# A change to a kernel

A Trainium2 kernel in Tile. Each change is traced through the code before it is run; then its result is given, and at the end why.

## The inputs

From the reference program:

~~~python
D_MODEL = 1024
BATCH = 1
SEQ = 1024
DEPTH = 2
GRID_W = 64
CTX_LEN = 256
N_MIXERS = 4
MIX_CONV = 0
MIX_POOL = 1
MIX_MLA = 2
MIX_CHUNK = 3
BRANCH = D_MODEL
EPS = 1e-6
CONV_WIDTH = 31
POOL_WINDOWS = (2, 4, 8, 16)
POOL_GROUP = BRANCH // len(POOL_WINDOWS)
MLA_HEADS = D_MODEL // 128
MLA_NOPE = 128
MLA_ROPE = 64
MLA_V = 128
MLA_Q_RANK = 3 * D_MODEL // 8
MLA_KV_RANK = D_MODEL // 4
MLA_KVC = MLA_KV_RANK + MLA_ROPE
MLA_SCALE = (MLA_NOPE + MLA_ROPE) ** -0.5
ROPE_THETA = 10000.0
Q_BLOCK = 128
CHUNK = 128
CHUNK_GROUPS = 8
CHUNK_GC = BRANCH // CHUNK_GROUPS
kernel_name = 'hybrid_interleaved_diffusion_block'
_drawn_inputs = setup_inputs
def setup_inputs(seed: int = 0) -> dict:
    key = jax.random.key(seed)
    ks = iter(jax.random.split(key, 40))
    def nrm(shape, s):
        return jax.random.normal(next(ks), shape, jnp.float32) * s
    nA, nB, nC, nD = (_n_layers_of(k) for k in range(N_MIXERS))
    D, E = D_MODEL, BRANCH
    HQK = MLA_HEADS * (MLA_NOPE + MLA_ROPE)
    HKV = MLA_HEADS * (MLA_NOPE + MLA_V)
    HV = MLA_HEADS * MLA_V
    return {
        'x': nrm((BATCH, SEQ, D), 1.0),
        'c': nrm((BATCH, D), 1.0),
        'ctx': nrm((BATCH, CTX_LEN, D), 1.0),
        'c_ctx': nrm((D,), 1.0),
        'norm_g': 1.0 + nrm((DEPTH, D), 0.05),
        'w_mod': nrm((DEPTH, D, 3 * D), 0.5 * D ** -0.5),
        'b_mod': nrm((DEPTH, 3 * D), 0.01),
        'cv_w_in': nrm((nA, D, 3 * E), D ** -0.5),
        'cv_dw': nrm((nA, CONV_WIDTH, E), CONV_WIDTH ** -0.5),
        'cv_db': nrm((nA, E), 0.01),
        'cv_ln_g': 1.0 + nrm((nA, E), 0.05),
        'cv_ln_b': nrm((nA, E), 0.01),
        'cv_w_out': nrm((nA, E, D), E ** -0.5),
        'pl_w_in': nrm((nB, D, 2 * E), D ** -0.5),
        'pl_w_grp': nrm((nB, len(POOL_WINDOWS), POOL_GROUP, POOL_GROUP), POOL_GROUP ** -0.5),
        'pl_scale': 1.0 + nrm((nB, E), 0.05),
        'pl_w_out': nrm((nB, E, D), E ** -0.5),
        'ml_w_in': nrm((nC, D, MLA_KVC + MLA_Q_RANK + HV), D ** -0.5),
        'ml_q_norm': 1.0 + nrm((nC, MLA_Q_RANK), 0.05),
        'ml_kv_norm': 1.0 + nrm((nC, MLA_KV_RANK), 0.05),
        'ml_w_uq': nrm((nC, MLA_Q_RANK, HQK), MLA_Q_RANK ** -0.5),
        'ml_w_ukv': nrm((nC, MLA_KV_RANK, HKV), MLA_KV_RANK ** -0.5),
        'ml_nope_norm': 1.0 + nrm((nC, 2, MLA_NOPE), 0.05),
        'ml_rope_norm': 1.0 + nrm((nC, 2, MLA_ROPE), 0.05),
        'ml_w_out': nrm((nC, HV, D), HV ** -0.5),
        'ch_w_in': nrm((nD, D, 3 * E), D ** -0.5),
        'ch_ln_g': 1.0 + nrm((nD, E), 0.05),
        'ch_ln_b': nrm((nD, E), 0.01),
        'ch_w_s': nrm((nD, CHUNK_GROUPS, CHUNK, CHUNK), CHUNK ** -0.5),
        'ch_b_s': 1.0 + nrm((nD, CHUNK, CHUNK_GROUPS), 0.05),
        'ch_w_out': nrm((nD, E, D), E ** -0.5),
    }
def setup_inputs(seed=0):
    import zlib
    import numpy as np
    out = dict(_drawn_inputs(seed))
    spreads = {}
    factors = {'norm_g': 3.738,
     'b_mod': 6.801,
     'cv_db': 8.0,
     'cv_ln_g': 8.0,
     'cv_ln_b': 33.185,
     'pl_scale': 6.262}
    for name, (base, spread) in spreads.items():
        noise = np.random.default_rng([zlib.crc32(name.encode()), seed]).standard_normal(out[name].shape)
        drawn = base * np.exp(spread * noise) if base else spread * noise
        out[name] = jnp.asarray(drawn.astype(out[name].dtype))
    for name, factor in factors.items():
        out[name] = (out[name] * factor).astype(out[name].dtype)
    return out
~~~

## The kernel

This version passes the check below.

~~~python
from contextlib import ExitStack, contextmanager
from itertools import islice
import concourse.bass as bass
import concourse.tile as tile
from concourse import mybir
from concourse.masks import make_identity
from concourse._compat import with_exitstack
F32 = mybir.dt.float32
F32R = mybir.dt.float32r
AF = mybir.ActivationFunctionType
ALU = mybir.AluOpType
P = 128
D = 1024
L = 1024
KT = 8
HW = 512
TAPS = 31
MID = TAPS // 2
EPS = 1e-6
PAD = 8
FIRST = 4
POOL_CT = ((1, 3, 5), (1, 3, 5, 6, 7))
PAIRS = ((0, 2), (1, 3), (4, 6), (5, 7))
CORD = [ct for p in PAIRS for ct in p]
FILL = (4, 6, 5, 7)
EARLY = 12
MIX_AT = 4
ZORD = ((0, 1, 2, 3, 4, 6, 5, 7), (0, 1, 2, 3, 5, 6, 7, 4))
ZDVE = (2, 1)
HOLD = (4, 4, 4, 4)
GAPS = (2, 3, 1, 3)
LAST = 2
MID_OUT = 6
WE = (0, 1, 0, 1)
WP = 0
TAIL = 8
NA = HW - TAIL
NB = L - NA
V_C, V_G0, V_G1, V_DB, V_LG, V_LB, V_PS, V_BM, V_DW = 0, 1, 2, 3, 4, 5, 6, 7, 13
NV = V_DW + TAPS
AFTER = mybir.DependencyInfo(mybir.DependencyClass.NoSync, mybir.DependencyReason.DATA)
CONVS = [
    [(0, 0), (0, 1), (0, 2), (0, 3), (0, 4)],
    [(0, 5)],
    [(0, 6)],
    [(0, 7)],
    [(1, 0), (1, 1), (1, 2), (1, 3), (1, 4), (1, 5), (1, 6), (1, 7)],
]
@with_exitstack
def hybrid_kernel(ctx, tc, xT, vecs, wm, cv_first, cv_w, cv_wo, pl_w, pl_grp, pl_wo, out):
    nc = tc.nc
    const = ctx.enter_context(tc.tile_pool(name="const", bufs=1))
    S = ctx.enter_context(tc.tile_pool(name="sb", bufs=1))
    PS = ctx.enter_context(tc.tile_pool(name="ps", bufs=1, space=bass.MemoryType.PSUM))
    DR = ctx.enter_context(tc.tile_pool(name="dr", bufs=1, space=bass.MemoryType.DRAM))
    RINGS = {"w": 4, "raw": 4, "sg": 2, "sq": 2, "pr": 2, "vs": 1}
    WIDTH = {"E": 2 * NB, "Z": 2 * (NB + 2 * PAD), "sg": NB + 2 * PAD, "pr": NB}
    LATER = 1 << 20
    tc.cur_priority = 4 * LATER
    pending = []
    @contextmanager
    def priority(shift):
        base = tc.cur_priority
        tc.cur_priority = base + shift
        yield
        tc.cur_priority = base
    def step(n=1):
        for _ in range(n):
            if pending and next(pending[0], None) is None:
                pending.pop(0)
    def unit(tag, name, dt=F32, cols=1024):
        width = WIDTH.get(tag[0], 1024)
        return S.tile([P, width], dt, tag=tag, name=name, bufs=RINGS.get(tag, 1))[:, :cols]
    def half(tag, name, dt=F32, cols=HW):
        return S.tile([P, WIDTH.get(tag, HW)], dt, tag=tag, name=name, bufs=RINGS[tag])[:, :cols]
    def raw(name):
        return unit("raw", name)
    def bank(tag, name):
        return PS.tile([P, HW], F32, tag=tag, name=name, bufs={"mm": 5, "ax": 1, "cv": 2}[tag])
    def mmps(name):
        return bank("mm", name)
    def axps(name):
        return bank("ax", name)
    def hs(h):
        return slice(h * HW, (h + 1) * HW)
    def bl(j):
        return slice(j * P, (j + 1) * P)
    def packed(tags, name):
        res = []
        for j, tag in enumerate(tags):
            u = unit(tag, f"{name}{j}")
            res += [u[:, hs(0)], u[:, hs(1)]]
        return res
    def pair(region, i, name):
        return unit(f"{region}{i}", name + "h", F32R), unit(f"{region}{i + 1}", name + "l", F32R)
    VT = const.tile([P, KT, NV], F32, name="VT")
    nc.sync.dma_start(out=VT, in_=vecs)
    ident = const.tile([P, P], F32, name="ident")
    make_identity(nc, ident)
    ones = const.tile([P, P], F32, name="ones")
    nc.gpsimd.memset(ones, 1.0)
    onesd = const.tile([P, P], F32, name="onesd")
    nc.gpsimd.memset(onesd, 1.0 / D)
    mhalf = const.tile([P, 8], F32, name="mhalf")
    nc.gpsimd.memset(mhalf, -0.5)
    edge, ecol, n_edge = {}, const.tile([P, 32], F32, name="ecol"), 0
    for w in (2, 4, 8, 16):
        lo = n_edge
        for t in range(w // 2):
            nc.gpsimd.memset(ecol[:, n_edge : n_edge + 1], w / (t + w // 2))
            n_edge += 1
        mid = n_edge
        for t in range(L - w // 2 + 1, L):
            nc.gpsimd.memset(ecol[:, n_edge : n_edge + 1], w / (L - t + w // 2))
            n_edge += 1
        edge[w] = (lo, mid, n_edge)
    def vcol(ct, i):
        return VT[:, ct, i : i + 1]
    s_c = const.tile([P, KT], F32, name="s_c")
    nc.scalar.activation(s_c, VT[:, :, V_C], AF.Sigmoid)
    nc.vector.tensor_tensor(out=s_c, in0=s_c, in1=VT[:, :, V_C], op=ALU.mult)
    bsc = const.tile([P, 2, KT], F32, name="bsc")
    for i in range(2):
        nc.vector.tensor_scalar(bsc[:, i, :], VT[:, :, V_BM + 3 * i + 1], 1.0, None, ALU.add)
    def hi_part(hi, src, add=None):
        if add is None:
            return nc.scalar.copy(hi, src)
        return nc.scalar.activation(hi, src, AF.Identity, bias=add)
    def lo_part(hi, lo, src, add=None, eng=nc.vector):
        if add is None:
            return eng.tensor_tensor(out=lo, in0=src, in1=hi.bitcast(F32), op=ALU.subtract)
        return nc.vector.scalar_tensor_tensor(
            out=lo, in0=src, scalar=add, in1=hi.bitcast(F32), op0=ALU.add, op1=ALU.subtract
        )
    def split_to(hi, lo, src, add=None, eng=nc.vector):
        hi_part(hi, src, add)
        lo_part(hi, lo, src, add, eng)
        return hi, lo
    ordered = tc.keep_in_program_order
    @contextmanager
    def behind(instructions):
        with ExitStack() as stack:
            for i in instructions:
                stack.enter_context(tc.issue_after(i.ins))
            yield
    split_done = [None]
    def load_next(out, in_):
        ordered(nc.sync.dma_start(out=out, in_=in_))
    def load_split(src, name, slots=None, load=nc.sync.dma_start, eng=nc.vector):
        r = raw(name)
        load(out=r, in_=src)
        u = pair(*slots, name) if slots else (unit("w", name + "h", F32R), unit("w", name + "l", F32R))
        hi_part(u[0], r)
        split_done[0] = lo_part(*u, r, eng=eng)
        return u
    def mm3(ps, w, r, first, last):
        nc.tensor.matmul(ps, w[0], r[0], start=first, stop=False)
        nc.tensor.matmul(ps, w[0], r[1], start=False, stop=False)
        nc.tensor.matmul(ps, w[1], r[0], start=False, stop=last)
    def cut(pair, sl):
        return pair[0][:, sl], pair[1][:, sl]
    def gemm(ps, w, r, after=(), start=KT // 2):
        for kt in range(KT):
            with behind(after if kt >= start else ()):
                mm3(ps, cut(w, bl(kt)), r[kt], kt == 0, kt == KT - 1)
    def diagonals(dg, cols):
        return nc.vector.tensor_tensor(
            out=dg.rearrange("p (j q) -> p j q", j=4),
            in0=ident.unsqueeze(1).broadcast_to((P, 4, P)),
            in1=cols.unsqueeze(2).broadcast_to((P, 4, P)),
            op=ALU.mult,
        )
    spread_done = [None]
    def rstd_rows(total, name, fill=None):
        vp = axps(f"vp{name}")
        with priority(-LATER):
            for j in range(4):
                nc.tensor.matmul(vp[:, j : j + 1], total[:, bl(j)], ones[:, 0:1], start=True, stop=True)
        ve = S.tile([P, 4], F32, tag="ve", name=f"ve{name}", bufs=2)
        scaled = nc.vector.tensor_scalar(ve, vp[:, 0:4], 1.0 / D, EPS, ALU.mult, ALU.add)
        rs = S.tile([P, 4], F32, tag="vr", name=f"vr{name}", bufs=2)
        nc.gpsimd.tensor_tensor(out=rs, in0=ve, in1=mhalf[:, 0:4], op=ALU.pow)
        rb = axps(f"rb{name}")
        dg = half("sq", f"dg{name}")
        with priority(-LATER):
            spread = diagonals(dg, rs)
            done = nc.tensor.matmul(rb, ones, dg, start=True, stop=True)
        if fill is not None:
            fill(GAPS[2], scaled)
            fill(GAPS[3], spread)
        spread_done[0] = spread
        return rb, done
    def squares(xs, name, eng):
        total = half("vs", f"va{name}")
        def add(i):
            if i == 0:
                nc.scalar.activation(total, xs[i], AF.Square)
                return None
            sq = half("sq", f"sq{name}{i}")
            nc.scalar.activation(sq, xs[i], AF.Square)
            return eng.tensor_tensor(out=total, in0=total, in1=sq, op=ALU.add)
        return total, add
    def dot(w, out, eng):
        if eng is nc.vector:
            eng.scalar_tensor_tensor(
                out=w, in0=w, scalar=1.0, in1=s_row, op0=ALU.mult, op1=ALU.mult, accum_out=out
            )
        else:
            eng.tensor_tensor(out=w, in0=w, in1=s_row, op=ALU.mult)
            nc.scalar.activation(w, w, AF.Copy, accum_out=out)
    def gemv(layer, part, res, eng, after=()):
        for kt in range(KT):
            w = raw(f"wm{layer}{part}{kt}")
            nc.sync.dma_start(out=w, in_=wm[layer, part, kt])
            with behind(after):
                dot(w, res[:, kt : kt + 1], eng)
            if kt < KT - 1:
                yield True
        add = bsc[:, layer, :] if part == 1 else VT[:, :, V_BM + 3 * layer + part]
        nc.vector.tensor_tensor(out=res, in0=res, in1=add, op=ALU.add)
        if part == 1:
            nc.vector.tensor_tensor(out=res, in0=res, in1=VT[:, :, V_G0 + layer], op=ALU.mult)
    xs = [None, None]
    def load_x(h):
        xs[h] = packed([f"{'FZ'[h]}{j}" for j in range(4)], f"x{h}")
        for kt in range(KT):
            load_next(xs[h][kt], xT[bl(kt), hs(h)])
    def norm_x(h):
        total, add = squares(xs[h], f"x{h}", (nc.vector, nc.gpsimd)[h])
        for kt in range(KT):
            last = add(kt)
        return last, rstd_rows(total, f"x{h}")[0]
    a0 = const.tile([P, KT], F32, name="a0")
    sh0 = const.tile([P, KT], F32, name="sh0")
    s_row = const.tile([P, D], F32, name="s_row")
    for h in range(2):
        ps = mmps(f"ps_s{h}")
        dg = half("pr", f"dgs{h}")
        diagonals(dg, s_c[:, 4 * h : 4 * h + 4])
        nc.tensor.matmul(ps, ones, dg, start=True, stop=True)
        nc.scalar.copy(s_row[:, hs(h)], ps)
    def mod_block(kt):
        dots = []
        for part in range(2):
            w = unit("w" if part else "raw", f"wmb{kt}{part}")
            load_next(w, wm[0, part, kt])
            dots.append(S.tile([P, 1], F32, tag=f"dot{part}", name=f"dot{kt}{part}", bufs=2))
            dot(w, dots[part], (nc.gpsimd, nc.vector)[part])
        nc.vector.tensor_tensor(out=sh0[:, kt : kt + 1], in0=dots[0], in1=vcol(kt, V_BM), op=ALU.add)
        nc.vector.tensor_scalar(
            a0[:, kt : kt + 1], dots[1], bsc[:, 0, kt : kt + 1], vcol(kt, V_G0), ALU.add, ALU.mult
        )
    hT = [[None] * KT, [None] * KT]
    hTu, hi_done, h_done = {}, [], []
    def modulate(h, kt):
        x, a, sh = xs[h][kt], a0[:, kt : kt + 1], sh0[:, kt : kt + 1]
        if kt % 2 == 0:
            hTu[h] = pair("EF"[h], kt, f"h{h}{kt}")
        hT[h][kt] = cut(hTu[h], hs(kt % 2))
        if h == 0:
            with behind(h_done[-1:]):
                nc.vector.scalar_tensor_tensor(out=x, in0=x, scalar=a, in1=rbs[0], op0=ALU.mult, op1=ALU.mult)
            hi_done.append(hi_part(hT[h][kt][0], x, sh))
            h_done.append(lo_part(*hT[h][kt], x, sh))
        else:
            (nc.vector, nc.gpsimd)[kt % 2].tensor_tensor(out=x, in0=x, in1=rbs[1], op=ALU.mult)
            nc.scalar.activation(x, x, AF.Identity, scale=a, bias=sh)
            split_to(*hT[h][kt], x)
    ys = [None] * KT
    def gate_ab(ct, h, pa, pb):
        if ys[ct] is None:
            ys[ct] = unit(f"Y{ct}", f"y{ct}")
        sg = half("sg", f"sig{ct}{h}")
        return [
            nc.scalar.activation(sg, pb, AF.Sigmoid),
            nc.vector.tensor_tensor(out=ys[ct][:, hs(h)], in0=pa, in1=sg, op=ALU.mult),
        ]
    load_x(0)
    with priority(-LATER):
        x_done, rb = norm_x(0)
    rbs = [rb, None]
    rb_kept = half("pr", "rbs0")
    nc.scalar.copy(rb_kept[:, :HW], rb)
    w0 = []
    fronts = [(n, ct) for ct in range(FIRST) for n in (1, 0)][:-1]
    pf = {f: bank("cv" if i < 2 else "mm", f"pf{f[0]}{f[1]}") for i, f in enumerate(fronts)}
    def wfirst(kt, n, ct):
        return cut(w0[kt], slice((n * FIRST + ct) * P, (n * FIRST + ct + 1) * P))
    for kt in range(KT):
        with behind([x_done] + hi_done[:1] if kt == 1 else [x_done]):
            mod_block(kt)
            w0.append(
                load_split(
                    cv_first[kt],
                    f"w0{kt}",
                    ("Q", 2 * kt) if kt < 4 else ("Y", 2 * kt - 4) if kt < 7 else None,
                    load_next,
                )
            )
        modulate(0, kt)
        rbs[0] = rb_kept[:, :HW]
        if kt < KT - LAST:
            for (n, ct), ps in pf.items():
                mm3(ps, wfirst(kt, n, ct), hT[0][kt], kt == 0, False)
        if kt == 3:
            load_x(1)
        if kt == 5:
            _, rb = norm_x(1)
            rbs[1] = half("pr", "rbs1")
            nc.scalar.copy(rbs[1], rb)
    for ct in (1, 2, 0, 3):
        for n in (1, 0):
            if (n, ct) in pf:
                for kt in range(KT - LAST, KT):
                    mm3(pf[n, ct], wfirst(kt, n, ct), hT[0][kt], False, kt == KT - 1)
    for ct in (1, 2, 0):
        gated = gate_ab(ct, 0, pf[0, ct], pf[1, ct])
    for kt in range(KT):
        modulate(1, kt)
    gt0, sh1, a1, gt1 = (const.tile([P, KT], F32, name=n) for n in ("gt0", "sh1", "a1", "gt1"))
    early = [gemv(0, 2, gt0, nc.gpsimd), gemv(1, 0, sh1, nc.vector)]
    for i in range(KT):
        with behind(gated if i >= 3 else []):
            for job in early:
                next(job, None)
    pending.append(gemv(1, 1, a1, nc.vector))
    for h, ct in [(0, FIRST - 1)] + [(1, ct) for ct in range(FIRST)]:
        ps = [pf.get((n, ct)) if h == 0 else None for n in range(2)]
        for n in (1, 0):
            if ps[n] is None:
                ps[n] = mmps(f"pg{n}{ct}{h}")
                for kt in range(KT):
                    mm3(ps[n], wfirst(kt, n, ct), hT[h][kt], kt == 0, kt == KT - 1)
        gate_ab(ct, h, ps[0], ps[1])
    zs = [[None] * KT, [None] * KT]
    zu = {}
    def span(h, k):
        s = k - MID
        a, b = max(h * HW, -s), min((h + 1) * HW, L - s)
        return slice(a - h * HW, b - h * HW), slice(a + s, b + s)
    def conv(h, ct, taps=None, count=None):
        with priority(LATER * (1 + h)):
            for _ in islice(taps or conv_taps(h, ct), count):
                pass
    def conv_taps(h, ct):
        y = ys[ct]
        p = [ct in q for q in PAIRS].index(True)
        if (h, p) not in zu:
            zu[h, p] = unit(("Z0", "Z1", "Z2", "Z3", "Y8", "Y9", "Y0", "Y1")[4 * h + p], f"z{h}{p}")
        z = zs[h][ct] = zu[h, p][:, hs(PAIRS[p].index(ct))]
        def dw(k):
            return vcol(ct, V_DW + k)
        order = [MID, MID - 1] + [k for k in range(TAPS) if k not in (MID, MID - 1)]
        if ct in POOL_CT[h]:
            for k in order:
                o, i = span(h, k)
                if k == MID:
                    nc.scalar.activation(z, y[:, i], AF.Identity, scale=dw(k), bias=vcol(ct, V_DB))
                else:
                    pr = half("pr", f"pr{h}{ct}{k}")
                    nc.scalar.activation(pr[:, o], y[:, i], AF.Copy, scale=dw(k))
                    nc.gpsimd.tensor_tensor(out=z[:, o], in0=z[:, o], in1=pr[:, o], op=ALU.add)
                yield
            return
        acc = [bank("cv", f"cv{h}{ct}{j}") for j in range(2)]
        for n, k in enumerate(order):
            o, i = span(h, k)
            a = acc[n % 2]
            if n < 2:
                nc.vector.tensor_scalar(a[:, o], y[:, i], dw(k), None, ALU.mult)
                if o.start:
                    nc.vector.memset(a[:, : o.start], 0.0)
            else:
                nc.vector.scalar_tensor_tensor(
                    out=a[:, o], in0=y[:, i], scalar=dw(k), in1=a[:, o], op0=ALU.mult, op1=ALU.add
                )
            yield
        nc.scalar.activation(z, acc[0], AF.Identity, bias=vcol(ct, V_DB))
        nc.vector.tensor_tensor(out=z, in0=z, in1=acc[1], op=ALU.add)
    for ct in range(FIRST, KT):
        wb = load_split(cv_w[KT + ct], f"wb{ct}")
        step(2)
        wa = load_split(cv_w[ct], f"wa{ct}")
        step(2)
        ps = {}
        for h in range(2):
            for n, w in ((1, wb), (0, wa)):
                ps[n, h] = mmps(f"ps{n}{ct}{h}")
                gemm(ps[n, h], w, hT[h])
            gate_ab(ct, h, ps[0, h], ps[1, h])
        for job in CONVS[ct - FIRST]:
            conv(*job)
    sgd = [[DR.tile([P, 1024], F32, name=f"sgd{h}{j}") for j in range(4)] for h in range(2)]
    def gate_g(ct, halves, after=(), start=KT // 2):
        wg = load_split(cv_w[2 * KT + ct], f"wg{ct}{halves[0]}")
        for h in halves:
            ps = mmps(f"psg{ct}{h}")
            gemm(ps, wg, hT[h], after, start)
            s = half("sg", f"sgw{ct}{h}")
            nc.scalar.activation(s, ps, AF.Silu)
            i = CORD.index(ct)
            nc.sync.dma_start(out=sgd[h][i // 2][:, hs(i % 2)], in_=s)
    for ct in CORD[:6]:
        gate_g(ct, (0,) if ct in FILL else (0, 1))
    sums_done = [None, None]
    def layernorm(h, fill=None):
        z = [zs[h][ct] for ct in CORD]
        zsum = half("vs", f"zsum{h}")
        first, *others = [zs[h][ct] for ct in ZORD[h]]
        for i, v in enumerate(others):
            eng = nc.vector if i >= KT - 1 - ZDVE[h] else nc.gpsimd
            last = eng.tensor_tensor(out=zsum, in0=zsum if i else first, in1=v, op=ALU.add)
            if eng is nc.gpsimd:
                sums_done[h] = last
        mu = axps(f"mu{h}")
        with priority(-LATER):
            nc.tensor.matmul(mu, onesd, zsum, start=True, stop=True)
        if fill is not None:
            fill(GAPS[0], last)
        total = half("vs", f"va{h}")
        for i in range(KT):
            nc.vector.tensor_tensor(out=z[i], in0=z[i], in1=mu, op=ALU.subtract)
            if i == 0:
                nc.scalar.activation(total, z[i], AF.Square)
                continue
            sq = half("pr" if h and i % 2 else "sq", f"sqz{h}{i}")
            if h == 0 and i % 2:
                nc.vector.tensor_tensor(out=sq, in0=z[i], in1=z[i], op=ALU.mult)
            else:
                nc.scalar.activation(sq, z[i], AF.Square)
            added = nc.vector.tensor_tensor(out=total, in0=total, in1=sq[:, :HW], op=ALU.add)
        if fill is not None:
            fill(GAPS[1], added)
        return z, *rstd_rows(total, f"z{h}", fill)
    def gate_norm(h, z, rb):
        y1, gates = [], []
        for p in range(KT // 2):
            gates.append(unit(("Q6", "Q7", "Y2", "Y4")[2 * h + p % 2], f"sgr{h}{p}"))
            nc.sync.dma_start(out=gates[p], in_=sgd[h][p])
            u = pair("E", 2 * p, f"y1{h}{p}")
            y1 += [cut(u, hs(j)) for j in range(2)]
        for i in range(-2, KT):
            if i >= 0:
                ordered(nc.vector.tensor_tensor(out=z[i], in0=z[i], in1=gates[i // 2][:, hs(i % 2)], op=ALU.mult))
                ordered(nc.vector.tensor_copy(y1[i][0], z[i]))
                end = ordered(lo_part(*y1[i], z[i]))
            if i + 2 < KT:
                ct, v = CORD[i + 2], z[i + 2]
                mul = nc.vector.tensor_tensor(out=v, in0=v, in1=rb, op=ALU.mult)
                if i > -2:
                    ordered(mul)
                last = nc.scalar.activation(v, v, AF.Silu, scale=vcol(ct, V_LG), bias=vcol(ct, V_LB))
        return y1, [last, end]
    x1d = [DR.tile([P, L], F32, name=f"x1d{m}") for m in range(KT)]
    def out_half(h, y1, ws, done):
        group = len(ws)
        x1 = packed([f"Z{j}" for j in range(4)], f"xr{h}")
        for m in range(KT):
            nc.sync.dma_start(out=x1[m], in_=xT[bl(m), hs(h)])
        total, add = squares(x1, f"y{h}", nc.vector)
        def finish(m, ps):
            nc.vector.scalar_tensor_tensor(
                out=x1[m], in0=ps, scalar=gt0[:, m : m + 1], in1=x1[m], op0=ALU.mult, op1=ALU.add
            )
            nc.sync.dma_start(out=x1d[m][:, hs(h)], in_=x1[m])
            add(m)
        pss = [mmps(f"pso{h}{m}") for m in range(group)]
        for i, kt in enumerate(CORD):
            for m in range(group):
                mm3(pss[m], cut(ws[m], bl(kt)), y1[i], i == 0, i == KT - 1)
        for m in range(group):
            finish(m, pss[m])
        for m in range(group, KT):
            with behind(done if h == 0 and m < group + 2 else []):
                w = load_split(cv_wo[m], f"wo{h}{m}", eng=(nc.vector, nc.gpsimd)[h])
            ps = mmps(f"pso{h}{m}")
            for i, kt in enumerate(CORD):
                mm3(ps, cut(w, bl(kt)), y1[i], i == 0, i == KT - 1)
            finish(m, ps)
        return x1, total
    def h2_half(h, x1, total, region, first):
        rb, rb_done = rstd_rows(total, f"y{h}")
        res = []
        for kt in range(KT + 1):
            if kt < KT:
                if kt % 2 == 0:
                    u = pair(region, first + kt, f"h2{h}{kt}")
                x = x1[kt]
                mul = nc.vector.scalar_tensor_tensor(
                    out=x, in0=x, scalar=a1[:, kt : kt + 1], in1=rb, op0=ALU.mult, op1=ALU.mult
                )
                if kt:
                    ordered(mul)
                res.append(cut(u, hs(kt % 2)))
                hi_part(res[kt][0], x, sh1[:, kt : kt + 1])
            if kt:
                end = ordered(lo_part(*res[kt - 1], x1[kt - 1], sh1[:, kt - 1 : kt]))
        return res, end, rb_done
    ws = [load_split(cv_wo[m], f"wo0{m}", ("Q", 2 * m)) for m in range(3)]
    step(100)
    early_taps = conv_taps(1, 0)
    def fill(count, ins):
        with behind([ins]):
            conv(1, 0, early_taps, count)
    z, rb, rb_done = layernorm(0, fill)
    gate_g(CORD[6], (0,), [rb_done], HOLD[0])
    gate_g(CORD[7], (0,), [rb_done], 0)
    y1, done = gate_norm(0, z, rb)
    with behind(done[1:]):
        conv(1, 0, early_taps)
        for ct in (1, 3):
            conv(1, ct)
        taps = conv_taps(1, 2)
        conv(1, 2, taps, EARLY)
    x1, total = out_half(0, y1, ws, done)
    h2_0, h2_done, rb_done = h2_half(0, x1, total, "Q", 0)
    for ct in FILL:
        gate_g(ct, (1,), [rb_done] if ct == FILL[-1] else [], HOLD[1])
    vtail = const.tile([P, KT, 2 * PAD], F32, name="vtail")
    qtail = const.tile([P, KT, TAIL], F32, name="qtail")
    pieces = [[slice(0, NA)], [slice(0, NB // 2), slice(NB // 2, NB)]]
    count = [NA, NB]
    lo_at = [HW, NB]
    y2, first_q = [[], []], [None, None]
    def hi_lo(u, part):
        return u[:, : count[part]], u[:, lo_at[part] : lo_at[part] + count[part]]
    def window_mean(ct, part, v, s):
        w, n = 2 << (ct // 2), count[part]
        m = n + 2 * PAD - 1
        nc.vector.tensor_tensor(out=s[:, :m], in0=v[:, :m], in1=v[:, 1 : m + 1], op=ALU.add)
        step = 2
        while step < w:
            m -= step
            nc.vector.tensor_tensor(out=s[:, :m], in0=s[:, :m], in1=s[:, step : step + m], op=ALU.add)
            step *= 2
        lo, mid, hi = edge[w]
        b = PAD - w // 2
        if part == 0:
            e, f = slice(b, b + mid - lo), slice(lo, mid)
        else:
            e, f = slice(b + n - (hi - mid), b + n), slice(mid, hi)
        if f.stop > f.start:
            nc.gpsimd.tensor_tensor(out=s[:, e], in0=s[:, e], in1=ecol[:, f], op=ALU.mult)
        s = s[:, b : b + n]
        nc.vector.scalar_tensor_tensor(
            out=s, in0=s, scalar=1.0 / w, in1=v[:, PAD : PAD + n], op0=ALU.mult, op1=ALU.subtract
        )
        return split_to(*hi_lo(unit(f"Z{1 + ct % 2}", f"pd{ct}{part}", F32R, 2 * lo_at[part]), part), s)
    def layer1_group(g, part, h2, early=()):
        n = count[part]
        wide = n + 2 * PAD
        r = raw(f"gr{g}{part}")[:, :HW]
        nc.sync.dma_start(out=r, in_=pl_grp[:, hs(g)])
        u = unit(f"Y{((3, 5), (0, 1))[part][g % 2]}", f"grs{g}{part}", F32R)
        gr = split_to(*cut((u, u[:, HW:]), slice(0, HW)), r)
        sums = unit("Z0", f"s{g}{part}", cols=WIDTH["Z"])
        gate = unit("Z3", f"q{g}{part}", cols=WIDTH["Z"])
        pd, sg, psv = [], [], []
        if g == 0:
            ws = early[:2] or [load_split(pl_w[ct], f"wv{ct}{part}") for ct in range(2)]
            psv = [mmps(f"psv{ct}{part}") for ct in range(2)]
            for kt in range(KT):
                for w, ps in zip(ws, psv):
                    mm3(ps, cut(w, bl(kt)), h2[kt], kt == 0, kt == KT - 1)
        for j in range(2):
            ct = 2 * g + j
            if g:
                step(2)
                w = load_split(pl_w[ct], f"wv{ct}{part}", eng=nc.gpsimd if part and g else nc.vector)
                psv.append(mmps(f"psv{ct}{part}"))
                gemm(psv[j], w, h2)
            v = half("sg", f"v{ct}{part}", cols=wide)
            if part == 0:
                nc.gpsimd.memset(v[:, :PAD], 0.0)
            else:
                nc.gpsimd.tensor_copy(v[:, : 2 * PAD], vtail[:, ct, :])
                nc.gpsimd.memset(v[:, wide - PAD :], 0.0)
            at = PAD if part == 0 else 2 * PAD
            nc.scalar.copy(v[:, at : at + HW], psv[j])
            if part == 0:
                nc.gpsimd.tensor_copy(vtail[:, ct, :], v[:, HW - PAD : HW + PAD])
            pd.append(window_mean(ct, part, v, sums[:, j * wide : (j + 1) * wide]))
        for j in range(2):
            ct = 2 * g + j
            if g == 0 and early:
                w = early[2 + j]
            else:
                w = load_split(pl_w[KT + ct], f"wq{ct}{part}", eng=nc.gpsimd if part and g else nc.vector)
            if ct == 1:
                first_q[part] = split_done[0]
            if g:
                step()
            ps = mmps(f"psq{ct}{part}")
            gemm(ps, w, h2)
            q = gate[:, j * NB : (j + 1) * NB]
            at = 0 if part == 0 else TAIL
            if part:
                nc.gpsimd.tensor_copy(q[:, :TAIL], qtail[:, ct, :])
            nc.scalar.activation(q[:, at : at + HW], ps, AF.Silu)
            if part == 0:
                nc.gpsimd.tensor_copy(qtail[:, ct, :], q[:, NA:HW])
            sg.append(q[:, :n])
        return g, part, gr, pd, sg
    def layer1_mix(g, part, gr, pd, sg):
        for m in range(2):
            ct = 2 * g + m
            for i, piece in enumerate(pieces[part]):
                ps = bank(("mm", "cv")[part], f"psy{ct}{part}{i}")[:, : piece.stop - piece.start]
                for k in range(2):
                    c0 = k * 256 + m * P
                    mm3(ps, cut(gr, slice(c0, c0 + P)), cut(pd[k], piece), k == 0, k == 1)
                nc.vector.scalar_tensor_tensor(
                    out=sg[m][:, piece], in0=ps, scalar=vcol(ct, V_PS), in1=sg[m][:, piece], op0=ALU.mult, op1=ALU.mult
                )
            u = unit(f"{'FE'[part]}{ct}", f"y2{ct}{part}", F32R, 2 * lo_at[part])
            y2[part].append(split_to(*hi_lo(u, part), sg[m]))
    def layer1_out(part, ms, ahead=(), last=None, after=(), start=KT // 2):
        at = part * NA
        def finish(m, pss):
            xt = half("pr", f"xf{m}{part}", cols=count[part])
            nc.sync.dma_start(out=xt, in_=x1d[m][:, at : at + count[part]])
            for ps, piece in zip(pss, pieces[part]):
                nc.vector.scalar_tensor_tensor(
                    out=xt[:, piece], in0=ps, scalar=gt1[:, m : m + 1], in1=xt[:, piece], op0=ALU.mult, op1=ALU.add
                )
            nc.sync.dma_start(out=out[bl(m), at : at + count[part]], in_=xt)
        def banks(m):
            return [
                mmps(f"psf{m}{part}{i}")[:, : piece.stop - piece.start] for i, piece in enumerate(pieces[part])
            ]
        if ahead:
            pss = [banks(m) for m in ms[: len(ahead)]]
            for kt in range(KT):
                if kt == MIX_AT:
                    layer1_mix(*last)
                for w, ps in zip(ahead, pss):
                    for p, piece in zip(ps, pieces[part]):
                        mm3(p, cut(w, bl(kt)), cut(y2[part][kt], piece), kt == 0, kt == KT - 1)
            for i, (m, ps) in enumerate(zip(ms, pss)):
                with behind(spread_done if part == 0 and i >= 2 else []):
                    finish(m, ps)
        for m in ms[len(ahead) :]:
            w = load_split(pl_wo[m], f"wp{m}{part}", eng=nc.gpsimd)
            ps = banks(m)
            for p, piece in zip(ps, pieces[part]):
                gemm(p, w, [cut(y, piece) for y in y2[part]], after, start)
            finish(m, ps)
    pending.append(gemv(1, 2, gt1, nc.vector))
    ahead = []
    for g in range(4):
        if g:
            layer1_mix(*group)
        group = layer1_group(g, 0, h2_0)
        if g == 0:
            with behind([first_q[0]]):
                conv(1, 2, taps)
                for ct in range(4, KT):
                    conv(1, ct)
        if g:
            ahead += [load_split(pl_wo[m], f"wp{m}0", ("E", 2 * m)) for m in ((0,), (1,), (2, 3))[g - 1]]
    step(100)
    z, rb, rb_done = layernorm(1)
    layer1_out(0, range(MID_OUT - 1), ahead, group)
    layer1_out(0, [MID_OUT - 1], (), None, [rb_done], HOLD[2])
    y1, done = gate_norm(1, z, rb)
    with behind([sums_done[1]]):
        ws = [load_split(cv_wo[m], f"wo1{m}", ("Q", 2 * m), eng=nc.gpsimd) for m in range(4)]
    x1, total = out_half(1, y1, ws, done)
    early = []
    def load_early(n):
        for i in range(n):
            k = len(early)
            w = (pl_w[k], pl_w[k], pl_w[KT + k - 2], pl_w[KT + k - 2])[k]
            early.append(load_split(w, f"we{k}", ("Q", 2 * k), eng=(nc.vector, nc.gpsimd)[WE[k]]))
    load_early(WP)
    h2_1, _, rb_done = h2_half(1, x1, total, "Y", 2)
    for m in range(MID_OUT, KT):
        layer1_out(0, [m], (), None, [rb_done] if m == KT - 1 else [], HOLD[3])
    load_early(4 - len(early))
    for g in range(4):
        if g:
            layer1_mix(*group)
        group = layer1_group(g, 1, h2_1, early)
    ahead = [load_split(pl_wo[m], f"wp{m}1", ("Q", 4 + 2 * m)) for m in range(2)]
    layer1_out(1, range(KT), ahead, group)
def kernel(**inputs):
    import numpy as np
    import concourse.bacc as bacc
    from concourse.bass_utils import run_bass_kernel_spmd as run
    g = {k: np.asarray(v) for k, v in inputs.items()}
    def cols(v):
        return v.reshape(-1, KT, P).transpose(2, 1, 0)
    def tiles(w):
        k, n = w.shape
        return w.reshape(k // P, P, n // P, P).transpose(2, 1, 0, 3).reshape(n // P, P, k)
    vecs = np.concatenate(
        [
            cols(v)
            for v in (
                g["c"], g["norm_g"], g["cv_db"], g["cv_ln_g"], g["cv_ln_b"], g["pl_scale"], g["b_mod"], g["cv_dw"][0]
            )
        ],
        axis=2,
    )
    wf = g["cv_w_in"][0].reshape(KT, P, 3, D)[:, :, :2, : FIRST * P]
    arrays = {
        "xT": g["x"][0].T,
        "vecs": vecs,
        "wm": g["w_mod"].transpose(0, 2, 1).reshape(2, 3, KT, P, D),
        "cv_first": wf.reshape(KT, P, 2 * FIRST * P),
        "cv_w": tiles(g["cv_w_in"][0]),
        "cv_wo": tiles(g["cv_w_out"][0]),
        "pl_w": tiles(g["pl_w_in"][0]),
        "pl_grp": g["pl_w_grp"][0].reshape(4, 2, P, 256).transpose(2, 0, 1, 3).reshape(P, 2048),
        "pl_wo": tiles(g["pl_w_out"][0]),
    }
    arrays = {k: np.ascontiguousarray(v) for k, v in arrays.items()}
    nc = bacc.Bacc("TRN2", target_bir_lowering=False, num_devices=1)
    args = [
        nc.dram_tensor(f"in_{k}", v.shape, mybir.dt.from_np(v.dtype), kind="ExternalInput").ap()
        for k, v in arrays.items()
    ]
    out = nc.dram_tensor("out_yT", (D, L), F32, kind="ExternalOutput").ap()
    with tile.TileContext(nc, schedule_with_timeline_sim=True) as tc:
        hybrid_kernel(tc, *args, out)
    r = run(nc, [{f"in_{k}": v for k, v in arrays.items()}], core_ids=[0])
    return np.ascontiguousarray(r.results[0]["out_yT"].T).reshape(1, L, D)
~~~

## The check

Each version is built for the chip and then run in the instruction-level simulator with its race detector on. The run must end, and the outputs must be finite and agree with the reference within bounds. A version can fail by a data race, a semaphore race, a deadlock, NaN or inf, wrong values, a read of memory that it has not written, or a refusal by the build. The simulator fills memory that was never written with NaN and refuses most reads of bytes that still belong to an earlier tile. Tile gives a tile its slot at its first write; tiles of one tag take their slots in the order in which the code first writes them, while other ready work may be reordered; a deadlock over slots is found when the kernel is built.

## Change 1, to the kernel above

~~~diff
--- before.py
+++ after.py
@@ -31,8 +31,11 @@
 GAPS = (2, 3, 1, 3)
 LAST = 2
 MID_OUT = 6
-WE = (0, 1, 0, 1)
-WP = 0
+WE = ((0, 0, 0, 0), (0, 1, 0, 1))
+W0 = 0
+SLOTS = ((("Y", 8), ("Y", 0), None, None), tuple(("Q", 2 * k) for k in range(4)))
+G1 = 0
+PSY = ("mm", "cv")
 TAIL = 8
 NA = HW - TAIL
 NB = L - NA
@@ -471,7 +474,7 @@
         for m in range(group):
             finish(m, pss[m])
         for m in range(group, KT):
-            with behind(done if h == 0 and m < group + 2 else []):
+            with behind([] if m >= group + 2 else done if h == 0 else spread_done if G1 else []):
                 w = load_split(cv_wo[m], f"wo{h}{m}", eng=(nc.vector, nc.gpsimd)[h])
             ps = mmps(f"pso{h}{m}")
             for i, kt in enumerate(CORD):
@@ -513,15 +516,26 @@
         taps = conv_taps(1, 2)
         conv(1, 2, taps, EARLY)
     x1, total = out_half(0, y1, ws, done)
+    def load_early(part):
+        return [
+            load_split(pl_w[(0, 1, KT, KT + 1)[k]], f"we{k}{part}", SLOTS[part][k], eng=(nc.vector, nc.gpsimd)[e])
+            for k, e in enumerate(WE[part])
+        ]
+    if W0 == 0:
+        early = load_early(0)
     h2_0, h2_done, rb_done = h2_half(0, x1, total, "Q", 0)
+    if W0 == 1:
+        early = load_early(0)
     for ct in FILL:
         gate_g(ct, (1,), [rb_done] if ct == FILL[-1] else [], HOLD[1])
+    if W0 == 2:
+        early = load_early(0)
     vtail = const.tile([P, KT, 2 * PAD], F32, name="vtail")
     qtail = const.tile([P, KT, TAIL], F32, name="qtail")
     pieces = [[slice(0, NA)], [slice(0, NB // 2), slice(NB // 2, NB)]]
     count = [NA, NB]
     lo_at = [HW, NB]
-    y2, first_q = [[], []], [None, None]
+    y2 = [[], []]
     def hi_lo(u, part):
         return u[:, : count[part]], u[:, lo_at[part] : lo_at[part] + count[part]]
     def window_mean(ct, part, v, s):
@@ -586,8 +600,6 @@
                 w = early[2 + j]
             else:
                 w = load_split(pl_w[KT + ct], f"wq{ct}{part}", eng=nc.gpsimd if part and g else nc.vector)
-            if ct == 1:
-                first_q[part] = split_done[0]
             if g:
                 step()
             ps = mmps(f"psq{ct}{part}")
@@ -605,7 +617,7 @@
         for m in range(2):
             ct = 2 * g + m
             for i, piece in enumerate(pieces[part]):
-                ps = bank(("mm", "cv")[part], f"psy{ct}{part}{i}")[:, : piece.stop - piece.start]
+                ps = bank(PSY[part], f"psy{ct}{part}{i}")[:, : piece.stop - piece.start]
                 for k in range(2):
                     c0 = k * 256 + m * P
                     mm3(ps, cut(gr, slice(c0, c0 + P)), cut(pd[k], piece), k == 0, k == 1)
@@ -645,14 +657,16 @@
             for p, piece in zip(ps, pieces[part]):
                 gemm(p, w, [cut(y, piece) for y in y2[part]], after, start)
             finish(m, ps)
+    early_done = [split_done[0]]
     pending.append(gemv(1, 2, gt1, nc.vector))
     ahead = []
     for g in range(4):
         if g:
             layer1_mix(*group)
-        group = layer1_group(g, 0, h2_0)
+        EF = lambda: early_done[0]
+        group = layer1_group(g, 0, h2_0, early)
         if g == 0:
-            with behind([first_q[0]]):
+            with behind([EF()]):
                 conv(1, 2, taps)
                 for ct in range(4, KT):
                     conv(1, ct)
@@ -666,17 +680,10 @@
     with behind([sums_done[1]]):
         ws = [load_split(cv_wo[m], f"wo1{m}", ("Q", 2 * m), eng=nc.gpsimd) for m in range(4)]
     x1, total = out_half(1, y1, ws, done)
-    early = []
-    def load_early(n):
-        for i in range(n):
-            k = len(early)
-            w = (pl_w[k], pl_w[k], pl_w[KT + k - 2], pl_w[KT + k - 2])[k]
-            early.append(load_split(w, f"we{k}", ("Q", 2 * k), eng=(nc.vector, nc.gpsimd)[WE[k]]))
-    load_early(WP)
     h2_1, _, rb_done = h2_half(1, x1, total, "Y", 2)
     for m in range(MID_OUT, KT):
         layer1_out(0, [m], (), None, [rb_done] if m == KT - 1 else [], HOLD[3])
-    load_early(4 - len(early))
+    early = load_early(1)
     for g in range(4):
         if g:
             layer1_mix(*group)
~~~

### Trace

1. The hunks, in order.
   - Constants: `WE` becomes a pair of rows. `W0`, `SLOTS`, `G1` and `PSY` are new, and `WP` goes.
   - `out_half`: the `behind` list becomes conditional on `G1 = 0`.
   - After `out_half(0, ...)`: a new `load_early(part)`, called at once because `W0 == 0`. It loads four split weights into tags Y8/Y9, Y0/Y1 and twice into ring `w`, through ring `raw`. `first_q` goes.
   - `layer1_group`: the `first_q` record goes.
   - `layer1_mix`: the bank tag comes from `PSY`.
   - Before the part 0 loop: `early_done = [split_done[0]]`. Group calls for part 0 now receive `early`, and the convs sit behind `EF()`.
   - Part 1: the old `load_early` goes, and `early = load_early(1)` follows the last `layer1_out(0, ...)` calls.

2. Small hunks first. With `G1 = 0` the `out_half` list is `[]` for m >= group + 2, `done` for h == 0, and `[]` otherwise, which equals the old expression. `PSY = ("mm", "cv")` equals the old literal. These change nothing.

3. Part 1. `WE[1]` is (0, 1, 0, 1) and `SLOTS[1]` is Q0, Q2, Q4, Q6, each with its neighbour. Weights are `pl_w[0], pl_w[1], pl_w[KT], pl_w[KT + 1]`. The old expression gave k = 0, 1 and then KT + 0, KT + 1. With `WP = 0` all four were already loaded at this place. Equal.

4. Names and values in part 0. `early[:2]` are value weights 0 and 1, `early[2 + j]` gate weights 0 and 1, as the g == 0 branch expects. For g > 0 both branches ignore `early`. `early_done` is read after `h2_half` and `gate_g`; `load_split` in `gate_g` overwrites `split_done[0]`, so the recorded instruction is the lo split of the last `wg` (ct = 7, half 1), not of an early weight. It still exists and runs on VectorE, so `behind` has a valid target. Only the order moves.

5. Does Y0/Y1 for `early[1]` collide? `ys[0]` and `ys[1]` live there, read by `conv(1, 0)` and `conv(1, 1)`, both traced in full before `load_early(0)`. The next Y0/Y1 tiles are `zu[1, 2]` and `zu[1, 3]`, created by `conv(1, 4)` and `conv(1, 5)` after `layer1_group(0, ...)`. So `early[1]` has a slot once the earlier convs end, and the z tiles follow its release. That pair of tags alone is sound.

6. Does Y8/Y9 for `early[0]` find a free slot? `conv_taps` takes `("Z0", "Z1", "Z2", "Z3", "Y8", "Y9", "Y0", "Y1")[4 * h + p]`. For h = 1, p = 0 (ct 0 and 2) this is Y8, and p = 1 (ct 1 and 3) is Y9. `conv(1, 0, early_taps)` runs to its end before `load_early(0)`, so its `nc.scalar.activation(z, acc[0], ...)` is the first write of the Y8 tile. `conv(1, 1)` writes Y9 likewise. `unit` gives these tags `bufs=1`. Hence `we00h` and `we00l` come second in Y8 and Y9 and must wait until the z tiles are released, after all their accessors.

7. When are those z tiles released? `conv(1, 2, taps)` still writes the second half of Y8. `layernorm(1)` then subtracts `mu` in place, and `gate_norm(1, z, rb)` multiplies, copies and splits: `nc.vector.tensor_copy(y1[i][0], z[i])`, `lo_part(*y1[i], z[i])`. Those are the last reads. For i = 0, z is ct 0, in Y8, and `y1[0]` lies in the pair E0/E1.

8. What must E0/E1 wait for? In code order, part 0 loads `ahead` with `("E", 2 * m)`, so `wp00` holds E0/E1 before `y1` of h = 1. It is released by the matmuls in `layer1_out(0, range(MID_OUT - 1), ahead, group)`. Those read `y2[0][kt]`, beginning with ct 0, which `layer1_mix` builds from group 0's `pd` and `sg`.

9. What does group 0 need? `ws = early[:2]`, then `mm3(ps, cut(w, bl(kt)), h2[kt], ...)`, so `psv00` reads `early[0]`, the tile in Y8/Y9. The chain closes: `we00` needs the z tile's release; the release needs `y1[0]` written in E0; E0 needs `wp00` consumed; that needs `y2[0]`; that needs `psv00`; that needs `we00`. No priority or reordering of ready work breaks it, since every link is data or a one-slot tag.

10. Ring `w`, four slots. `early[2]` and `early[3]` have slot `None`, so they take four `w` tiles: all slots. They are released by the `psq00` and `psq10` matmuls of group 0. The loop `for ct in FILL: gate_g(ct, (1,), ...)` is traced between, and each `wg` takes two `w` tiles, behind the early ones. The question is whether `psq` can run before those `wg`.
    - `psg41` and `psq00` share tag `mm`, and tiles of one tag are first written in code order, so `psg41` must be written first.
    - `psg41` needs `wg4`, which needs `w` slots, held by `early[2]` and `early[3]` until `psq` reads them.
    This is a second closed cycle, independent of Y8. Likewise `v0` in ring `sg` stands behind the `sgw` tiles.

11. Other classes. All new operands are shapes that `load_split` already handles; splits run on VectorE with SBUF operands, and F32R tiles are read through `bitcast`. The tags keep width 1024 and none is new, so space does not grow. Tile generates the semaphores. None of this is met before the slot wait.

12. Weighing. Two cycles hold on every schedule: Y8/Y9 still occupied by the layer-0 second-half conv outputs, and ring `w` filled by weights whose reader stands behind `gate_g` in tag `mm`. Either leaves the slot allocator unable to advance, which is found while the kernel is being built. The forecast is a deadlock over slots, ahead of any numeric effect.

Verdict before the run: it deadlocks (chance of passing: 3 in 100).

### Result

The version deadlocked.

~~~text
DeadlockException: Deadlock detected!
Tile sgr10_4447 (needed by I-4448, InstDMACopy from kernel.py::442) is waiting for a slot of tag 'Y2' of pool 'sb' (bufs=1); all of that tag's slots are held by y2_572.
Tile sgr11_4451 (needed by I-4452, InstDMACopy from kernel.py::442) is waiting for a slot of tag 'Y4' of pool 'sb' (bufs=1); all of that tag's slots are held by y4_997.
Tile pr151_3327 (needed by I-3328, InstActivation from kernel.py::364) is waiting for a slot of tag 'pr' of pool 'sb' (bufs=2); all of that tag's slots are held by pr150_3324, pr1514_3321.
Tile wg41h_2995 (needed by I-2997, InstTensorCopy from kernel.py::130) is waiting for a slot of tag 'w' of pool 'sb' (bufs=4); all of that tag's slots are held by we20h_2938, we20l_2939, we30h_2944, we30l_2945.
Tile we00h_2926 (needed by I-2928, InstTensorCopy from kernel.py::130) is waiting for a slot of tag 'Y8' of pool 'sb' (bufs=1); all of that tag's slots are held by z10_2242.
Tile z13_3319 (needed by I-3320, InstActivation from kernel.py::361) is waiting for a slot of tag 'Y1' of pool 'sb' (bufs=1); all of that tag's slots are held by we10l_2933.
Tile z12_3283 (needed by I-3411, InstActivation from kernel.py::361) is waiting for a slot of tag 'Y0' of pool 'sb' (bufs=1); all of that tag's slots are held by we10h_2932.
Tile wg71_3095 (needed by I-3096, InstDMACopy from kernel.py::154) is waiting for a slot of tag 'raw' of pool 'sb' (bufs=4); all of that tag's slots are held by we00_2924, wg41_2993, wg51_3061, wg61_3027.
If the tiles on a line above must be live at the same time, raise bufs= for their tag or give some of them another tag.
  line 731, in kernel: with tile.TileContext(nc, schedule_with_timeline_sim=True) as tc:
~~~

## Trying a fix

Steps 6 to 10 found it. `we00h` waits for Y8, held by `z10`; `wg41h` waits for `w`, filled by `we20` and `we30`; and `z13` waits for Y1, held by `we10l`. The four weights need other pairs: E0 to E7 lie idle between `out_half(0, ...)` and `wp00`.

~~~diff
--- before.py
+++ after.py
@@ -34,5 +34,5 @@
 WE = ((0, 0, 0, 0), (0, 1, 0, 1))
 W0 = 0
-SLOTS = ((("Y", 8), ("Y", 0), None, None), tuple(("Q", 2 * k) for k in range(4)))
+SLOTS = tuple(tuple((tag, 2 * k) for k in range(4)) for tag in "EQ")
 G1 = 0
 PSY = ("mm", "cv")
~~~

The early tiles follow `y1` of half 0 in E0 to E7, whose last readers are the matmuls of `out_half(0, ...)`. Their own readers are the matmuls of group 0, traced before `wp00` takes E0. Ring `w` stays free for `wg4`, and Y8 to Y1 keep only the z tiles. The tags exist with width 1040, so space does not grow. The risk is a further wait through `raw`, or the convs behind the last `wg7` split; neither seems to close a cycle. Chance of passing: 87 in 100.

The patched version passed the check.

The run confirms that four E pairs for part 0 end the deadlock; the patched version was not run on a chip. The patch cures the fault and keeps the early load. It gives up starting the splits before the `out_half(0, ...)` matmuls release E. "Y8 to Y1 keep only the z tiles" is false: `w06`, `ys[0]`, `ys[1]` and part 1 tiles use those tags too. Recording `early_done` directly after `load_early(0)` is untested.

## Why change 1 failed

A slot passes on only after every accessor of the tile that holds it, and tiles of one tag are first written in code order, so a tile loaded early must not hold a slot needed by work that its own readers wait for, nor await a slot whose release depends on those readers. Before the change, group 0 of part 0 loaded its weights into ring `w` after the `gate_g` calls over `FILL`, and the second-half z tiles had their Y tags undisturbed.

On a chip. The build stops while the instructions are being ordered, so no program exists and nothing reaches a chip.

The trace in hindsight. The forecast was right, and steps 6 and 10 decided it. Step 6 is false in "come second in Y8 and Y9": `("Y", 2 * kt - 4)` at kt = 6 puts the pair of `w06` there first, so `we00` is third; the z tiles still block it. Step 4's "Only the order moves" is true of the values but stops short: the VectorE work of `conv(1, 2)` and `conv(1, 4)` now stands behind the `wg71` split, which the blocked rings stop, one more link. The patched version keeps that edge and passes, so the edge alone closes no cycle. Step 11 is false in "splits run on VectorE": `hi_part` is `nc.scalar.copy` on ScalarE, and the lo parts all run on VectorE for the part 0 weights only, since `WE[1]` puts two of the part 1 lo parts on GpSimd, as before the change. Step 5 stopped at "That pair of tags alone is sound" and missed that `z12` and `z13`, waiting for `we10`, close a shorter cycle with `Y8` than the E0/E1 chain of steps 8 and 9. The patched version has neither of the trace's two cycles: its early weights follow `y1` of half 0 in E0 to E7 and take no slot of ring `w`.

To carry over. When a change moves a weight load ahead of other work, check for each of its tags whether the tile's reader must wait for work that needs a slot which the tile holds, and whether the release of the tile already in that slot waits for this reader. Either one closes a cycle.
